# A change to a kernel

A Trainium2 kernel in raw Bass. Each change is traced through the code before it is run; then its result is given, and at the end why.

## The inputs

From the reference program:

~~~python
D_MODEL = 1024
BATCH = 1
SEQ = 512
DEPTH = 2
A_HEAD_DIM = 64
A_Q_HEADS = 8
A_KV_HEADS = 2
WINDOW = 128
ROPE_THETA = 10000.0
B_HEADS = 4
B_HEAD_DIM = 128
B_CONV = 4
B_CHUNK = 64
LRU_WIDTH = D_MODEL
LRU_BLOCKS = 4
LRU_CONV = 4
LRU_C = 8.0
D_FF = 4 * D_MODEL
A_Q_W = A_Q_HEADS * A_HEAD_DIM
A_KV_W = A_KV_HEADS * A_HEAD_DIM
B_W = B_HEADS * B_HEAD_DIM
HYB_SPLITS = (A_Q_W, A_KV_W, A_KV_W, 3 * B_W, B_W, B_HEADS, B_HEADS)
HYB_PROJ = A_Q_W + 2 * A_KV_W + 4 * B_W + 2 * B_HEADS
MIX_W = A_Q_W + B_W
N_HYB = (DEPTH + 1) // 2
N_REC = DEPTH // 2
DN_ALPHA = (2 * DEPTH) ** 0.25
DN_BETA = (8 * DEPTH) ** -0.25
LN_EPS = 1e-5
NORM_EPS = 1e-6
HEAD_DIM = 64
A_GROUPS = ((128, 1), (512, 4), (2048, 16))
A_HEADS_PER_GROUP = 4
A_HEADS = A_HEADS_PER_GROUP * len(A_GROUPS)
A_WIDTH = A_HEADS * HEAD_DIM
B_HEADS_2 = D_MODEL // HEAD_DIM
B_WIDTH = B_HEADS_2 * HEAD_DIM
N_A = DEPTH // 2
N_B = DEPTH - N_A
D_FF_2 = 2816
CONV_W = 3
ROPE_DIM = HEAD_DIM // 4
BLK = 128
def setup_inputs(seed=0):
    out = dict(first_inputs(seed))
    for name, value in second_inputs(seed + 1).items():
        if name != "x":
            out[name + "_2"] = value
    return out
def setup_inputs(seed=0):
    import zlib
    import numpy as np
    out = dict(_drawn_inputs(seed))
    spreads = {}
    factors = {'hyb_sinks': 26.336,
     'hyb_a_log': 3.104,
     'hyb_norm_w': 23.337,
     'rec_b_a': 51.386,
     'rec_b_x': 8.0,
     'conv_b_2': 4.932}
    for name, (base, spread) in spreads.items():
        noise = np.random.default_rng([zlib.crc32(name.encode()), seed]).standard_normal(out[name].shape)
        drawn = base * np.exp(spread * noise) if base else spread * noise
        out[name] = __import__('jax').numpy.asarray(drawn.astype(out[name].dtype))
    for name, factor in factors.items():
        out[name] = (out[name] * factor).astype(out[name].dtype)
    return out
~~~

## The kernel

This version passes the check below. Parts that the changes do not touch are left out, as marked.

~~~python
import numpy as np
import concourse.bass as bass
from concourse import mybir
from contextlib import ExitStack
F = mybir.dt.float32
R = mybir.dt.float32r
B16 = mybir.dt.bfloat16
ACT = mybir.ActivationFunctionType
ALU = mybir.AluOpType
AXX = mybir.AxisListType.X
T = 512
ALPHA = 4 ** 0.25
NRAW, NW = 3, 4
VEC_SIZES = [
    ("ln1g", 16), ("ln1b", 16), ("ln2g", 16), ("ln2b", 16), ("ng", 64), ("kvn", 8),
    ("hcw", 48), ("hnw", 1), ("sink", 8), ("alog", 1), ("dtb", 1),
    ("rcw", 32), ("rcb", 8), ("rba", 8), ("rbx", 8), ("lam", 8),
    ("bf", 1), ("fcw", 264), ("fcb", 88),
# ... lines 19 to 25 left out
SMALL = ["ident", "onesd", "ones", "rot1", "rot2", "causal"]
C0 = [("cos", 512), ("sin", 512), ("mi", 128), ("ms", 128), ("lv", 896), ("sel", 512), ("slide", 256)]
C2 = [("cos", 512), ("sin", 512), ("dil1", 256), ("dil3", 128), ("sel2", 256)]
def places(parts):
    at, out = 0, {}
    for name, k in parts:
        out[name] = (at, k)
# ... lines 33 to 38 stand in the diff
        out = []
        for q in range(4):
            out += [(f"w1_{l}", q * 8 + m, 8) for m in range(8)]
            out += [(f"w2_{l}", q * 8 + m, 8) for m in range(8)]
        return out
    def ffn(l):
        out = []
        for q, n in enumerate((8, 8, 6)):
            out += [(f"up_{l}", 2 * (q * 8 + i) + s, 8) for i in range(n) for s in range(2)]
            out += [(f"dn{n}_{l}", (q * 8 if n == 8 else 0) + m, n) for m in range(8)]
        return out
    plan += mlp(0)
    plan += [("rin", i, 8) for i in range(8)] + [("rwg", i, 8) for i in range(4)]
    plan += [("rin", i, 8) for i in range(8, 16)]
    plan += [("rwo", i, 8) for i in range(8)]
# ... lines 54 to 60 stand in the diff
class Signal:
    def __init__(self, sem):
        self.sem, self.n, self.value = sem, 0, {}
    def at(self, key, by=1):
        self.n += by
        self.value[key] = self.n
        return self.sem, by
class Lane:
    def __init__(self, e):
        self.e, self.met = e, {}
    def wait_ge(self, signal, key):
        if self.e is COUNT:
            return
        value = signal.value[key]
        if self.met.get(signal, 0) < value:
            self.met[signal] = value
            self.e.wait_ge(signal.sem, value)
class Count:
    def then_inc(self, sem, by):
        return self
# ... lines 81 to 86 left out
def build_program(nc, D):
    with ExitStack() as ctx:
        def sb(name, shape, dt=F):
            return ctx.enter_context(nc.sbuf_tensor(name, shape, dt))
        signals = []
        def signal(name):
            signals.append(Signal(ctx.enter_context(nc.semaphore("s_" + name))))
            return signals[-1]
# ... lines 95 to 97 left out
        X = sb("X", [128, 8, T])
        with nc.sbuf_tensor("XH", [128, 8, T], R) as XH, nc.sbuf_tensor("XL", [128, 8, T], R) as XL:
            pass
        XF = sb("XF", [128, 16, T])
        Y = sb("Y", [128, 8, T])
        TM = sb("TM", [128, 8, T])
        VEC = sb("VEC", [128, NVEC])
        CST = sb("CST", [128, len(SMALL) * 128])
        COL = sb("COL", [128, 256])
        identb = sb("IDB", [128, 128], B16)[:, :]
        causal = sb("CSL", [128, 128], B16)[:, :]
        with nc.sbuf_tensor("H", [128, 32, T], R) as H:
            pass
        AR = sb("AR", [128, 32, T])
        PS = [ctx.enter_context(nc.psum_tensor(f"ps{i}", [128, T], F)) for i in range(8)]
        cst = {n: CST[:, 128 * i:128 * i + 128] for i, n in enumerate(SMALL)}
        ident, ones, onesd = cst["ident"], cst["ones"], cst["onesd"]
        EPS5, EPS6 = COL[:, 254:255], COL[:, 255:256]
        S1, S2, RS = TM[:, 0, :], TM[:, 1, :], TM[:, 2, :]
        XHS, XLS = [XH[:, k, :] for k in range(8)], [XL[:, k, :] for k in range(8)]
        Yf = Y[:, :, :].rearrange("p a b -> p (a b)")
        ARf = AR[:, :, :].rearrange("p a b -> p (a b)")
        at0, n0 = places(C0)
        at2, n2 = places(C2)
        def vec(name, i=0, n=1, lo=0, hi=128):
            a = VEC_AT[name] + i
            return VEC[lo:hi, a:a + n]
        def c_of(base, at, name, lo=0, hi=128):
            a, k = at[name]
            return base[lo:hi, a:a + k]
        def c0(name, lo=0, hi=128):
            return c_of(Yf, at0, name, lo, hi)
        def c2(name, lo=0, hi=128):
            return c_of(ARf[:, 18 * T:], at2, name, lo, hi)
        def f32(ap):
            return ap.bitcast(F)
        def sl(i):
            return AR[:, i, :]
        def run(steps, n=None):
            while n is None or n > 0:
                if next(steps, "end") == "end":
                    break
                n = None if n is None else n - 1
        PLAN = plan_units()
        UNIT = {}
        for u, (name, at, kb) in enumerate(PLAN):
# ... lines 144 to 153 left out
        w_hi, w_lo, unit_done = signal("w_hi"), signal("w_lo"), signal("unit")
        def load_weights(sp, g):
# ... lines 156 to 162 left out
            if g >= NRAW:
                _, _, _, _, before, m = GROUPS[g - NRAW]
                sp.wait_ge(w_lo, before + m - 1)
            sp.e.dma_start(dst, src).then_inc(*raw[g % NRAW].at(g, 16))
        def split_hi(act, upto):
            for u in range(act.units, min(upto, len(PLAN))):
                (g, k), n, s = GROUP_OF[u], PLAN[u][2] * 128, u % NW
                if u == 0:
                    act.wait_ge(raw_first, 0)
                else:
                    act.wait_ge(raw[g % NRAW], g)
                if u >= NW:
                    act.wait_ge(unit_done, u - NW)
                act.e.activation(WH[:, s, 0:n], RAW[:, g % NRAW, k, 0:n], ACT.Copy).then_inc(*w_hi.at(u))
            act.units = max(act.units, min(upto, len(PLAN)))
        def split_lo(dve, upto):
            for u in range(dve.units, min(upto, len(PLAN))):
                (g, k), n, s = GROUP_OF[u], PLAN[u][2] * 128, u % NW
                dve.wait_ge(w_hi, u)
                dve.e.tensor_tensor(WL[:, s, 0:n], RAW[:, g % NRAW, k, 0:n], f32(WH[:, s, 0:n]),
                                    ALU.subtract).then_inc(*w_lo.at(u))
            dve.units = max(dve.units, min(upto, len(PLAN)))
        def split_for(split, lane, us, i, beside=0):
            if i == 0 and beside:
                split(lane, us[0] + NW)
            split(lane, us[i] + NW + (1 if i < beside else 0))
        def claim(pe, b):
            for taken, key in pe.until.pop(b, []):
                pe.wait_ge(taken, key)
# ... lines 192 to 197 left out
        def unit(pe, u, b, xh, xl, ready, fill=None):
            kb = PLAN[u][2]
            claim(pe, b)
            pe.wait_ge(w_lo, u)
            for k in range(kb):
                pe.wait_ge(*ready[k])
                mm = three(pe, PS[b][:, :], u, k, xh[k], xl[k], k == 0, k == kb - 1)
                if k == kb - 1:
                    mm.then_inc(*unit_done.at(u))
                if fill:
                    fill(k)
        def beside(pe, us, banks, xh, xl, ready):
            kb = PLAN[us[0]][2]
            for k in range(kb):
                for u, b in zip(us, banks):
                    if k == 0:
                        claim(pe, b)
                        pe.wait_ge(w_lo, u)
                    pe.wait_ge(*ready[k])
                    mm = three(pe, PS[b][:, :], u, k, xh[k], xl[k], k == 0, k == kb - 1)
                    if k == kb - 1:
                        mm.then_inc(*unit_done.at(u))
                    if (k, u) != (kb - 1, us[-1]):
                        yield
        def unit_tok(pe, us, banks, ready, strided, fill=None):
# ... lines 223 to 229 left out
            for t in range(4):
                c = w * (t % (4 // n))
                out = PS[banks[t * n // 4]][:, c:c + w]
                for k in range(8):
# ... lines 234 to 238 left out
                    mm = pe.e.matmul(out, XL[:, k, tk], wh, start=False, stop=False)
                    if n == 2 and t == 3 and k == 7:
                        mm.then_inc(*unit_done.at(us[0]))
                    mm = pe.e.matmul(out, XH[:, k, tk], wl, start=False, stop=k == 7)
                    if t == 3 and k == 7:
                        mm.then_inc(*unit_done.at(us[-1]))
                    if fill and k % 2:
                        fill(4 * t + k // 2)
        def busy(pe, n):
            for _ in range(n):
                pe.e.matmul(PS[7][:, 0:128], ident, ident, start=True, stop=True)
        def ready_of(stage, n=8):
            return [(x_lo, (stage, k)) for k in range(n)]
        x_in = [signal(f"x_in{m}") for m in range(8)]
        c_vec, c_cst, c_c0, c_c2 = signal("c_vec"), signal("c_cst"), signal("c_c0"), signal("c_c2")
        eps_set, const_b = signal("eps"), signal("const_b")
        x_hi, x_lo, x_mix, x_norm = signal("x_hi"), signal("x_lo"), signal("x_mix"), signal("x_norm")
        ev_act, ev_dve, act_own, dve_own = signal("ev_act"), signal("ev_dve"), signal("act_own"), signal("dve_own")
        st_sq, st_s2, st_s1, st_s1d, st_sum = [signal("st_" + n) for n in ("sq", "s2", "s1", "s1d", "sum")]
        st_m2, st_var, st_r = signal("st_m2"), signal("st_var"), signal("st_r")
        ln_c, ln_p, rs_sq, rs_sum = signal("ln_c"), signal("ln_p"), signal("rs_sq"), signal("rs_sum")
        gate_act, gate_dve, gate_pool = signal("gate_act"), signal("gate_dve"), signal("gate_pool")
        cv_act, cv_dve = signal("cv_act"), signal("cv_dve")
        rp_in, rp_rot, rp_sin, rp_cos, rp_out = [signal("rp_" + n) for n in ("in", "rot", "sin", "cos", "out")]
        nm_sq, nm_sum, nm_ln, nm_rs, nm_out = [signal("nm_" + n) for n in ("sq", "sum", "ln", "rs", "out")]
        at_s, at_mx, at_m, at_x, at_r, at_n = [signal("at_" + n) for n in ("s", "mx", "m", "x", "r", "n")]
        at_t, at_e, at_o, at_out = [signal("at_" + n) for n in ("t", "e", "o", "out")]
# ... lines 266 to 272 stand in the diff
            act.wait_ge(*ready)
            if m == 0:
                if n:
                    act.wait_ge(st_r, n - 1)
                act.e.activation(S2, y, ACT.Square).then_inc(*st_sq.at((n, 0)))
# ... lines 278 to 280 left out
            act.e.activation(TM[:, 6 + m % 2, :], y, ACT.Square).then_inc(*st_sq.at((n, m)))
        def stat_dve(dve, n, m, y, mean):
            if m:
# ... lines 284 to 286 left out
                dve.e.tensor_tensor(S2, S2, TM[:, 6 + m % 2, :], ALU.add).then_inc(*st_s2.at((n, m)))
            if mean and m == 7:
                dve.wait_ge(st_s1, (n, 6))
                dve.e.tensor_tensor(S1, S1, y, ALU.add).then_inc(*st_s1d.at(n))
        def stat_pool(pool, n, m, y, ready):
            if m == 7:
                return
            pool.wait_ge(*ready)
# ... lines 295 to 331 left out
        LN = [("ln1", 0, ("hwo",), "mlp0"), ("ln2", 0, ("mlp", 0, 3), "rin"),
# ... lines 333 to 344 left out
        def layer_norm_dve(dve, n):
            _, _, mix, stage = LN[n]
            stats_end_dve(dve, n)
            for i in range(10):
# ... lines 349 to 354 left out
                if 0 <= m and n < 3:
                    dve.wait_ge(x_norm, (n, m))
                    dve.e.tensor_tensor(XL[:, m, :], X[:, m, :], f32(XH[:, m, :]), ALU.subtract).then_inc(*x_lo.at((stage, m)))
        def layer_norm_pool(pool, n):
            for i in range(8):
                t = TM[:, 3 + i % 3, :]
                pool.wait_ge(ln_c, (n, i))
                pool.wait_ge(st_r, n)
                pool.e.tensor_tensor(t, t, RS, ALU.mult).then_inc(*ln_p.at((n, i)))
        def layer_norm_act(act, n):
            name, l, _, stage = LN[n]
            stats_end_act(act, n, True)
            for m in range(8):
                t = TM[:, 3 + m % 3, :]
                g, b = vec(name + "g", 8 * l + m), vec(name + "b", 8 * l + m)
                act.wait_ge(ln_p, (n, m))
                if n < 3:
                    act.wait_ge(unit_done, UNIT[READ_BEFORE[stage]][-1])
                    act.e.activation(XH[:, m, :], t, ACT.Identity, bias=b, scale=g).then_inc(*x_hi.at((stage, m)))
                act.e.activation(X[:, m, :], t, ACT.Identity, bias=b, scale=g).then_inc(*x_norm.at((n, m)))
                if n == 3:
                    act.wait_ge(x_norm, (n, m))
                    if m > 1:
                        act.wait_ge(rs_sum, ("ln", m - 2))
                    act.e.activation(TM[:, 6 + m % 2, :], X[:, m, :], ACT.Square).then_inc(*rs_sq.at(("ln", m)))
            if n == 3:
# ... lines 381 to 387 stand in the diff
                    if i > 2:
                        dve.wait_ge(x_lo, (stage, i - 3))
                    dve.wait_ge(st_r, r)
                    dve.wait_ge(*X_FROM[stage][i])
                    dve.e.scalar_tensor_tensor(TM[:, 3 + i % 3, :], X[:, i, :], vec(gname, gi + i), RS,
                                               ALU.mult, ALU.mult).then_inc(*ln_c.at((stage, i)))
                m = i - 2
                if 0 <= m:
                    dve.wait_ge(x_hi, (stage, m))
                    dve.e.tensor_tensor(XL[:, m, :], TM[:, 3 + m % 3, :], f32(XH[:, m, :]),
                                        ALU.subtract).then_inc(*x_lo.at((stage, m)))
        def rms_apply_act(act, stage):
            for m in range(8):
                act.wait_ge(unit_done, UNIT[LAST_OF_XH[stage]][-1])
                act.wait_ge(ln_c, (stage, m))
                act.e.activation(XH[:, m, :], TM[:, 3 + m % 3, :], ACT.Copy).then_inc(*x_hi.at((stage, m)))
        def rms_add_dve(dve, n, gi, on_pool, each=None):
            for i in range(10):
                if i < 8:
                    t = TM[:, 3 + i % 3, :]
                    dve.wait_ge(st_r, n)
                    if i > 2:
                        dve.wait_ge(*X_ADDED[n][i - 3])
                    dve.e.scalar_tensor_tensor(t, Y[:, i, :], vec("ng", gi + i), RS, ALU.mult, ALU.mult).then_inc(*ln_c.at((n, "y", i)))
                    if i not in on_pool:
                        dve.wait_ge(ln_c, (n, "y", i))
                        dve.e.tensor_tensor(X[:, i, :], X[:, i, :], t, ALU.add).then_inc(*x_mix.at((("add", n), i)))
                if each and i > 1:
                    each(i - 2)
        def rms_add_pool(pool, n, on_pool):
            for i in on_pool:
                pool.wait_ge(ln_c, (n, "y", i))
# ... lines 420 to 426 stand in the diff
                pe.wait_ge(rs_sq, (n, m))
                pe.e.matmul(PS[6][:, :], onesd, TM[:, 6 + m % 2, :], start=m == 0, stop=m == 7).then_inc(*rs_sum.at((n, m)))
            busy(pe, 12)
            pe.until[6] = [(st_r, (n, "x"))]
        def rms_squares_act(act, n, m):
            act.wait_ge(*X_ADDED[n][m])
            if m > 1:
                act.wait_ge(rs_sum, (n, m - 2))
            act.e.activation(TM[:, 6 + m % 2, :], X[:, m, :], ACT.Square).then_inc(*rs_sq.at((n, m)))
        def rms_end_act(act, n):
            act.wait_ge(rs_sum, (n, 7))
            act.wait_ge(ln_c, (n, "y", 7))
            rstd_act(act, RS, PS[6][:, :], 1.0, EPS6, ("rstd", n, "x")).then_inc(*st_r.at((n, "x")))
        def rms_add_on_pe(pe, n, stage):
            steps = beside(pe, UNIT[stage][:3], (0, 1, 2), XHS, XLS, ready_of(stage))
            claim(pe, 6)
            for m in range(8):
                run(steps, 3 if m < 7 else None)
                pe.wait_ge(rs_sq, (n, m))
                pe.e.matmul(PS[6][:, :], onesd, TM[:, 6 + m % 2, :], start=m == 0, stop=m == 7).then_inc(*rs_sum.at((n, m)))
            pe.until[6] = [(st_r, (n, "x"))]
        def rms_add_on_dve(dve, n, gi, gj, stage):
            def low(m):
                dve.wait_ge(x_hi, (stage, m))
# ... lines 451 to 503 left out
        def softplus_act(act, own, out, x, tmp, ready):
            u, w, l, d = tmp
            act.wait_ge(*ready)
            act.e.activation(u, x, ACT.Abs).then_inc(*gate_act.at((own, "abs")))
            yield
            act.wait_ge(gate_act, (own, "abs"))
            act.e.activation(u, u, ACT.Exp, scale=-1.0).then_inc(*gate_act.at((own, "exp")))
            yield
            yield
            act.wait_ge(gate_dve, (own, "w"))
            act.e.activation(l, w, ACT.Ln).then_inc(*gate_act.at((own, "ln")))
            yield
            for _ in range(6):
                yield
        def softplus_dve(dve, own, out, x, tmp):
# ... lines 519 to 555 left out
        def rope_act(act, key, u, b, dst, scale, view=lambda bank: bank):
# ... lines 557 to 567 left out
        class Attention:
            def __init__(self, tag, jobs, sbanks, tbanks, lse=False):
                self.tag, self.jobs, self.sbanks, self.tbanks, self.lse = tag, jobs, sbanks, tbanks, lse
            def scores(self, i):
                return PS[self.sbanks[i % len(self.sbanks)]][:, 0:self.jobs[i]["nk"]]
            def turned(self, i):
                return PS[self.tbanks[i % len(self.tbanks)]]
        def acol(i, k):
            return COL[:, 8 * (i % 3) + k:8 * (i % 3) + k + 1]
        def attention_pe(pe, a, out_free):
            tag, jobs, ns, nt = a.tag, a.jobs, len(a.sbanks), len(a.tbanks)
            n = len(jobs)
            def scores(i):
                j = jobs[i]
                nk, w = j["nk"], j["mask"].shape[1]
# ... lines 583 to 590 left out
            for i in range(n + 3):
                t = i - 2
                if 0 <= t < n:
# ... lines 594 to 599 left out
                    for x in range(nb):
                        mm = pe.e.transpose(a.turned(t)[:, 128 * x:128 * x + 128], TM[:, t % 3, 128 * x:128 * x + 128], ident)
# ... lines 602 to 645 left out
        def attention_act(act, a, then):
            tag, jobs, n = a.tag, a.jobs, len(a.jobs)
            for i in range(n + 3):
                t = i - 2
                if 0 <= t < n:
                    nk = jobs[t]["nk"]
                    if t > 1:
                        act.wait_ge(at_o, (tag, t - 2))
                    act.wait_ge(at_t, (tag, t))
                    act.e.activation(TM[:, 3 + t % 2, 0:nk], a.turned(t)[:, 0:nk], ACT.Copy).then_inc(*at_e.at((tag, t)))
                if i < n:
                    j = jobs[i]
                    if i > 2:
                        act.wait_ge(at_t, (tag, i - 3))
                    act.wait_ge(at_m, (tag, i))
                    exp = act.e.activation(TM[:, i % 3, 0:j["nk"]], a.scores(i), ACT.Exp, bias=acol(i, 0), accum_out=acol(i, 1))
                    if "sink" in j:
                        exp = act.e.activation(acol(i, 2), j["sink"], ACT.Exp, bias=acol(i, 0))
                    exp.then_inc(*at_x.at((tag, i)))
                if 0 <= i - 3 < n:
                    then(i - 3)
                yield
        def mix_out_pe(pe, name, n, nk, banks, ahead=None):
# ... lines 669 to 901 left out
        AHEAD_BANKS = {"hwo": (4, 5, 6), "woa": (4, 5, 6), "wob": (3, 4, 5)}
        QKV, Z, QA = [sl(i) for i in range(12)], [sl(12 + i) for i in range(4)], [sl(16 + i) for i in range(4)]
        KA, VA, GR, BR = sl(20), sl(21), sl(22), sl(23)
# ... lines 905 to 1230 left out
            dve.e.tensor_tensor(c_, P, e_, ALU.mult).then_inc(*did.at("at"))
# ... lines 1232 to 1253 left out
                dve.e.tensor_tensor(f_, f_, P, ALU.subtract).then_inc(*did.at(("T", lv)))
# ... lines 1255 to 1267 left out
                    dve.e.tensor_copy(sn, P[:, 128:256]).then_inc(*did.at(("S", c)))
# ... lines 1269 to 1271 left out
                    dve.e.scalar_tensor_tensor(sn, so, gl[:, c:c + 1], P[:, 128:256], ALU.mult, ALU.add).then_inc(*did.at(("S", c)))
# ... lines 1273 to 1325 left out
            def out_free(i):
                j = window_jobs[i]["j"]
                if j:
                    pe.wait_ge(x_lo, ("hwo", j - 1))
                else:
                    claim(pe, 7)
# ... lines 1332 to 1343 left out
            def then(i):
                j = window_jobs[i]["j"]
                if i % 8 == 7:
                    act.wait_ge(at_o, ("win", i))
                    act.e.activation(XH[:, j, :], PS[7][:, :], ACT.Copy).then_inc(*x_hi.at(("hwo", j)))
# ... lines 1349 to 1351 left out
            def then(i):
                j = window_jobs[i]["j"]
                if i % 8 == 7:
                    dve.wait_ge(x_hi, ("hwo", j))
                    dve.e.tensor_tensor(XL[:, j, :], PS[7][:, :], f32(XH[:, j, :]), ALU.subtract).then_inc(*x_lo.at(("hwo", j)))
# ... lines 1357 to 1526 left out
        DQ, DK, DV = [sl(i) for i in range(6)], [sl(6 + i) for i in range(6)], [sl(12 + i) for i in range(6)]
        LC, NM = COL[:, 32:80], COL[:, 80:128]
# ... lines 1529 to 1540 left out
        QKV_UNITS = qkv_units()
# ... lines 1542 to 1549 left out
        DIL = [(0, (0, 1)), (0, (2, 3)), (1, (0, 1)), (1, (2, 3))] + [(jb, (0, 1, 2, 3)) for jb in range(2, 6)]
# ... lines 1551 to 1571 left out
        def dil_col(base, d, hp, n, count=1):
# ... lines 1573 to 1700 left out
        def v_pair_act(act, dst, us, banks):
            act.wait_ge(unit_done, us[1])
            if us[0] % NW > us[1] % NW:
                dst = dst[::-1]
            for i, b in enumerate(banks):
                src = PS[b][:, :].rearrange("p (t n c) -> p t n c", t=2, n=2)
                for n in range(2):
                    v = act.e.activation(dst[n][:, 256 * i:256 * i + 256].rearrange("p (t c) -> p t c", t=2), src[:, :, n, :], ACT.Copy)
            v.then_inc(*ev_act.at(us[1]))
        def dil_exp_act(act, d):
            blocks, _ = dil_blocks(d)
            for hp in range(2):
# ... lines 1713 to 1715 left out
                for n, cols, *_ in blocks:
                    e = act.e.activation(dil_p(d, hp)[:, cols], PS[4 + hp][:, cols], ACT.Exp,
                                         bias=dil_col(NM, d, hp, n), accum_out=dil_col(LC, d, hp, n))
# ... lines 1719 to 1760 left out
        def dil_max_dve(dve, d):
            jb, ns = DIL[d]
            blocks, width = dil_blocks(d)
            for hp in range(2):
# ... lines 1765 to 1768 left out
                else:
                    dve.e.reduce_max(dil_col(NM, d, hp, ns[0], len(ns)), PS[4 + hp][:, :].rearrange("p (a b) -> p a b", a=len(ns)),
                                     AXX, negate=True).then_inc(*dl_m.at((d, hp)))
        def dilated_in_dve(dve):
            us0 = UNIT["qkv"]
            def rope(i):
                _, _, what, jb = QKV_UNITS[i]
# ... lines 1776 to 1845 left out
        def dilated_mix_pe(pe):
            pe.until[4], pe.until[5], pe.until[6] = [[(dl_r, ("sum", g))] for g in range(3)]
            ahead = beside(pe, UNIT["woa"][:3], AHEAD_BANKS["woa"], XHS[:6], XLS[:6], ready_of("woa", 6))
            for jb in range(6):
# ... lines 1850 to 1857 left out
                for d in [d for d in range(8) if DIL[d][0] == jb]:
                    for n, cols, q, k, k0 in dil_blocks(d)[0]:
                        nb = (cols.stop - cols.start) // 128
                        for x in range(nb):
                            for hp in range(2):
                                lo = 64 * hp
                                pe.wait_ge(dl_e, (d, hp))
                                c = k0 + x
                                mm = pe.e.matmul(PS[b][lo:lo + 64, q], DV[jb][:, 128 * c + lo:128 * c + lo + 64],
# ... lines 1867 to 1877 left out
        def dilated_mix_act(act):
            def take(jb):
                act.wait_ge(dl_o, jb)
                act.e.activation(apart(DQ[jb], jb), beside4(PS[jb % 2][:, :], jb), ACT.Copy).then_inc(*dl_v.at(jb))
            take(0)
            for jb in range(6):
# ... lines 1884 to 1888 left out
                act.e.activation(XH[:, jb, :], DQ[jb], ACT.Copy).then_inc(*x_hi.at(("woa", jb)))
                if jb == 2:
                    split_hi(act, UNIT["woa"][0] + NW)
        def dilated_mix_dve(dve):
            for jb in range(6):
                dve.wait_ge(dl_w, jb)
                dve.wait_ge(dl_v, jb)
                dve.e.tensor_tensor(DQ[jb], DQ[jb], PS[2 + jb % 2][:, :], ALU.mult).then_inc(*dl_y.at(jb))
                dve.wait_ge(x_hi, ("woa", jb))
# ... lines 1898 to 2051 stand in the diff
            mix_out_pe(pe, "hwo", 0, 8, AHEAD_BANKS["hwo"], hybrid_mix_pe(pe))
            layer_norm_pe(pe, 0)
            mlp_pe(pe, 0)
            layer_norm_pe(pe, 1)
            recurrent_pe(pe)
# ... lines 2057 to 2061 left out
            mix_y_pe(pe, "woa", 4, 6, dilated_mix_pe(pe))
            stats_end_pe(pe, 4, False)
            rms_add_on_pe(pe, 4, "up_0")
# ... lines 2065 to 2073 left out
        def scalar_engine(act):
# ... lines 2075 to 2086 left out
            rms_apply_act(act, "qkv")
            dilated_in_act(act)
            dilated_mix_act(act)
            mix_y_act(act, "woa", 4, 6)
            stats_end_act(act, 4, False)
            rms_add_on_act(act, 4, 16, "up_0")
            ffn_act(act, 0, 5)
            stats_end_act(act, 5, False)
# ... lines 2095 to 2101 stand in the diff
            stats_end_act(act, 6, False)
            rms_add_on_act(act, 6, 48, "up_1")
            ffn_act(act, 1, 7)
            stats_end_act(act, 7, False)
        def vector_engine(dve):
# ... lines 2107 to 2109 left out
            mix_out_dve(dve, "hwo", 0, AHEAD_BANKS["hwo"], lambda m: (x_in[m], 0))
# ... lines 2111 to 2117 left out
            layer_norm_dve(dve, 3)
            rms_apply_dve(dve, "qkv", "ng", 0, "ln")
            dilated_in_dve(dve)
            dilated_mix_dve(dve)
            mix_y_dve(dve, "woa", 4)
# ... lines 2123 to 2129 stand in the diff
            rms_add_on_dve(dve, 6, 40, 48, "up_1")
            ffn_dve(dve, 1, 7)
            rms_add_dve(dve, 7, 56, ON_POOL[7])
        def gpsimd_engine(pool):
            start_pool(pool)
# ... lines 2135 to 2170 left out
        def _(eng):
            sync_engine(lane(eng))
        @block.tensor
        def _(eng):
            tensor_engine(lane(eng))
        @block.scalar
        def _(eng):
            scalar_engine(lane(eng))
        @block.vector
        def _(eng):
            vector_engine(lane(eng))
        @block.gpsimd
        def _(eng):
# ... lines 2184 to 2238 left out
def kernel(**inputs):
# ... lines 2240 to 2243 left out
    I = {k: _np.asarray(v) for k, v in inputs.items()}
# ... lines 2245 to 2256 left out
    qa, ka, va, qkv, z, be, al = _np.split(w, [512, 640, 768, 2304, 2816, 2820], axis=1)
# ... lines 2258 to 2291 left out
    def at(v, lo):
        out = _np.zeros((128, 1), f)
        out[lo:lo + v.shape[0], 0] = v
        return out
    V = dict(
# ... lines 2297 to 2315 left out
~~~

## The check

Each version is built for the chip and then run in the instruction-level simulator with its race detector on. The run must end, and the outputs must be finite and agree with the reference within bounds. A version can fail by a data race, a semaphore race, a deadlock, NaN or inf, wrong values, a read of memory that it has not written, or a refusal by the build. The simulator fills memory that was never written with NaN and refuses most reads of bytes that still belong to an earlier tile.

## Change 1, to the kernel above

~~~diff
--- before.py
+++ after.py
@@ -33,6 +33,7 @@
         at += k
     return out, at
 QKV_ORDER = [0, 1, 12, 13, 2, 9, 14, 15, 10, 11, 16, 17, 3, 4, 5, 6, 7, 8]
+KVF_ORDER = [0, 1, 2, 3, 4, 11, 12, 5, 6, 13, 14, 7, 8, 15, 16, 9, 10]
 def plan_units():
     plan = [("hyb", i, 8) for i in range(23)] + [("hwo", i, 8) for i in range(8)]
     def mlp(l):
@@ -54,7 +55,7 @@
     plan += mlp(1)
     plan += [("qkv", i, 8) for i in QKV_ORDER] + [("woa", i, 6) for i in range(8)]
     plan += ffn(0)
-    plan += [("kvf", i, 8) for i in range(17)] + [("wqb", i, 8) for i in range(8)]
+    plan += [("wqb", i, 8) for i in range(8)] + [("kvf", i, 8) for i in KVF_ORDER]
     plan += [("wob", i, 8) for i in range(8)]
     plan += ffn(1)
     return plan
@@ -266,7 +267,7 @@
         d_pe, d_act = [signal(f"d_pe{h}") for h in range(4)], [signal(f"d_act{h}") for h in range(4)]
         d_dve, d_pool = [signal(f"d_dve{h}") for h in range(4)], [signal(f"d_pool{h}") for h in range(4)]
         pe_own, pool_own = signal("pe_own"), signal("pool_own")
-        fox_in, out_done = signal("fox_in"), signal("out_done")
+        fox_in, out_done = [signal(f"fox_in{i}") for i in range(3)], signal("out_done")
         def tables(act):
             act.e.preload_act_table_set("natural_log_exp_and_others")
         def stat_act(act, n, m, y, ready):
@@ -381,7 +382,7 @@
                 act.wait_ge(rs_sum, ("ln", 7))
                 rstd_act(act, RS, PS[6][:, :], 1.0, EPS6, ("rstd", "ln")).then_inc(*st_r.at("ln"))
         X_FROM = {"qkv": [(x_norm, (3, m)) for m in range(8)]}
-        LAST_OF_XH = {"qkv": "w1_1", "up_0": "woa", "kvf": "up_0", "wqb": "kvf", "up_1": "wob"}
+        LAST_OF_XH = {"qkv": "w1_1", "up_0": "woa", "wqb": "up_0", "kvf": "wqb", "up_1": "wob"}
         def rms_apply_dve(dve, stage, gname, gi, r):
             for i in range(10):
                 if i < 8:
@@ -420,7 +421,7 @@
                 pool.e.tensor_tensor(X[:, i, :], X[:, i, :], TM[:, 3 + i % 3, :], ALU.add).then_inc(*ln_p.at((n, "add", i)))
         ON_POOL = {4: (2, 4, 6), 5: (1, 3, 5), 6: (2, 4, 6), 7: (1, 3, 5)}
         X_ADDED = {n: [(ln_p, (n, "add", i)) if i in ON_POOL[n] else (x_mix, (("add", n), i)) for i in range(8)] for n in ON_POOL}
-        X_FROM["kvf"] = X_FROM["wqb"] = X_ADDED[5]
+        X_FROM["wqb"] = X_ADDED[5]
         def rms_sums_pe(pe, n):
             claim(pe, 6)
             for m in range(8):
@@ -1898,154 +1899,273 @@
                 dve.e.tensor_tensor(XL[:, jb, :], DQ[jb], f32(XH[:, jb, :]), ALU.subtract).then_inc(*x_lo.at(("woa", jb)))
                 if jb == 2:
                     split_lo(dve, UNIT["woa"][0] + NW)
-        QZ, KC, FV = [sl(i) for i in range(16)], [sl(16 + i) for i in range(16)], [Y[:, i, :] for i in range(8)]
-        CR, ONE, NC = TM[0:16, 6, :], TM[0:16, 7, :], TM[0:16, 0, :]
+        FQ, FK, FV = [sl(i) for i in range(8)], [sl(8 + i) for i in range(8)], [Y[:, i, :] for i in range(8)]
+        GAINED = [sl(16 + i) for i in range(8)]
+        CUM = ARf[:, 26 * T:30 * T].bitcast(B16).rearrange("p (j t) -> p j t", j=8)
+        PIECE = ARf[0:16, 30 * T:30 * T + 768].bitcast(B16).rearrange("p (i t) -> p i t", i=3)
+        ONEB = ARf[:, 30 * T + 768:30 * T + 832].bitcast(B16)
+        CR, ONE = TM[0:16, 6, :], TM[0:16, 7, :]
         FROW = [TM[0:16, 3, :], TM[0:16, 4, :], TM[0:16, 5, :], TM[0:16, 0, :], TM[0:16, 1, :]]
+        fx_s, fx_m, fx_x, fx_r, fx_n = [signal("fx_" + n) for n in ("s", "m", "x", "r", "n")]
+        fx_t, fx_e, fx_o, fx_v = [signal("fx_" + n) for n in ("t", "e", "o", "v")]
         def kvf_units():
             us, out, i = UNIT["kvf"], [], 0
-            for what in ["f", 0, 1, "v0", "v2", "v4", "v6"] + list(range(2, 8)):
-                n = 2 if str(what)[0] == "v" else 1
-                out.append((us[i:i + n], [(i + x) % 4 for x in range(n)], what))
+            for what, jb in [("f", 0)] + [(c, 2 * g + x) for g in range(4) for c, x in (("k", 0), ("k", 1), ("vv", 0))]:
+                n = 2 if what == "vv" else 1
+                out.append((us[i:i + n], [(i + x) % 4 for x in range(n)], what, jb))
                 i += n
             return out
+        KVF_UNITS = kvf_units()
+        def places_of(i):
+            return 0 if i < 3 else 16 if KVF_UNITS[i][2] == "vv" else 8
+        FOX = [(jb, n) for jb in range(8) for n in range(4)]
+        FOX_AT = [at + 3 * n for at in (10, 23, 36, 49, 62, 76, 90, 102) for n in range(4)]
+        def fox_p(s, hp):
+            return TM[:, (2 * s + hp) % 6, :]
+        def fox_pt(s, hp, x=None):
+            jb, n = FOX[s]
+            at = (16 + 5 * (jb % 2)) * T + 1280 * hp + 64 * n * (n + 1)
+            return ARf[:, at:at + 128 * (n + 1)] if x is None else ARf[:, at + 128 * x:at + 128 * x + 128]
+        def fox_scores_pe(pe, s):
+            jb, n = FOX[s]
+            nk = 128 * (n + 1)
+            for hp in range(2):
+                lo = 64 * hp
+                if s:
+                    pe.wait_ge(fx_x, (s - 1, hp))
+                else:
+                    claim(pe, 4 + hp)
+                pe.e.matmul(PS[4 + hp][:, 0:nk], ONEB[lo:lo + 3, :], CUM[lo:lo + 3, jb, 0:nk], start=True, stop=False)
+            for hp in range(2):
+                pe.e.matmul(PS[4 + hp][:, nk - 128:nk], identb, causal, start=False, stop=False)
+            pe.wait_ge(ev_act, UNIT["kvf"][KVF_AT["k", jb]])
+            for hp in range(2):
+                lo = 64 * hp
+                pe.e.matmul(PS[4 + hp][:, 0:nk], FQ[jb][lo:lo + 64, 128 * n:128 * n + 128], FK[jb][lo:lo + 64, 0:nk],
+                            start=False, stop=True).then_inc(*fx_s.at((s, hp)))
+        KVF_AT = {(what, jb): us[0] - UNIT["kvf"][0] for us, _, what, jb in KVF_UNITS}
+        def fox_turn_pe(pe, s, hp):
+            _, n = FOX[s]
+            if (s, hp) == (0, 0):
+                claim(pe, 7)
+            else:
+                pe.wait_ge(fx_e, (s, 0) if hp else (s - 1, 1))
+            pe.wait_ge(fx_n, (s, hp))
+            for x in range(n + 1):
+                mm = pe.e.transpose(PS[7][:, 128 * x:128 * x + 128], fox_p(s, hp)[:, 128 * x:128 * x + 128], ident)
+            mm.then_inc(*fx_t.at((s, hp)))
+        def fox_out_pe(pe, jb, ns):
+            if ns[0] == 0:
+                if jb:
+                    pe.wait_ge(fx_v, jb - 1)
+                else:
+                    claim(pe, 6)
+            pe.wait_ge(ev_act, UNIT["kvf"][KVF_AT["vv", jb - jb % 2] + 1])
+            for n in ns:
+                s = 4 * jb + n
+                for x in range(n + 1):
+                    for hp in range(2):
+                        lo = 64 * hp
+                        pe.wait_ge(fx_e, (s, hp))
+                        mm = pe.e.matmul(PS[6][lo:lo + 64, 128 * n:128 * n + 128], FV[jb][:, 128 * x + lo:128 * x + lo + 64],
+                                         fox_pt(s, hp, x), start=x == 0, stop=x == n)
+            if ns[-1] == 3:
+                mm.then_inc(*fx_o.at(jb))
+        def fox_steps_pe(pe):
+            pe.wait_ge(pool_own, "ones")
+            for i in range(3):
+                pe.wait_ge(fox_in[i], 1)
+            place = 0
+            for s, (jb, n) in enumerate(FOX):
+                while place < FOX_AT[s]:
+                    yield
+                    place += 1
+                if s > 1:
+                    fox_turn_pe(pe, s - 2, 0)
+                fox_scores_pe(pe, s)
+                yield
+                place += 1
+                if s > 1:
+                    fox_turn_pe(pe, s - 2, 1)
+                if 0 < jb < 7 and n > 1:
+                    fox_out_pe(pe, jb - 1, (0, 1, 2) if n == 2 else (3,))
+            while place < 112:
+                yield
+                place += 1
+            for s in (30, 31):
+                for hp in range(2):
+                    fox_turn_pe(pe, s, hp)
         def fox_in_pe(pe):
-            ready = ready_of("kvf")
-            run(beside(pe, UNIT["kvf"][:3], (0, 1, 2), XHS, XLS, ready))
-            for us, banks, what in kvf_units():
-                if len(us) == 2:
-                    unit_tok(pe, us, banks, ready, False)
-                elif us[0] >= UNIT["kvf"][3]:
-                    unit(pe, us[0], banks[0], XHS, XLS, ready)
-                for b in banks:
-                    pe.until[b] = [(ev_act, us[-1])]
             wqb, ready = UNIT["wqb"], ready_of("wqb")
             run(beside(pe, wqb[:3], (0, 1, 2), XHS, XLS, ready))
             for i, u in enumerate(wqb):
                 if i >= 3:
                     unit(pe, u, i % 4, XHS, XLS, ready)
-                pe.until[i % 4] = [(ev_act, u), (ev_dve, u)]
+                pe.until[i % 4] = [(ev_act, u)]
+            ready, steps = ready_of("kvf"), fox_steps_pe(pe)
+            for i, (us, banks, what, jb) in enumerate(KVF_UNITS):
+                fill = (lambda k: run(steps, 1)) if i > 2 else None
+                if what == "vv":
+                    unit_tok(pe, us, banks, ready, False, fill)
+                else:
+                    unit(pe, us[0], banks[0], XHS, XLS, ready, fill)
+                for b in banks:
+                    pe.until[b] = [(ev_act, us[-1])]
+            run(steps)
+        def fox_exp_act(act, s):
+            _, n = FOX[s]
+            nk = 128 * (n + 1)
+            for hp in range(2):
+                act.wait_ge(fx_m, (s, hp))
+                if s > 2:
+                    act.wait_ge(fx_t, (s - 3, hp))
+                act.e.activation(fox_p(s, hp)[:, 0:nk], PS[4 + hp][:, 0:nk], ACT.Exp, bias=fox_col(s, hp, 0),
+                                 accum_out=fox_col(s, hp, 1)).then_inc(*fx_x.at((s, hp)))
+        def fox_col(s, hp, k):
+            at = 32 + 8 * (s % 3) + 4 * hp + k
+            return COL[:, at:at + 1]
+        def fox_keep_act(act, s, hp):
+            _, n = FOX[s]
+            act.wait_ge(fx_t, (s, hp))
+            act.e.activation(fox_pt(s, hp), PS[7][:, 0:128 * (n + 1)], ACT.Copy).then_inc(*fx_e.at((s, hp)))
+        def fox_take_act(act, jb):
+            act.wait_ge(fx_o, jb)
+            act.e.activation(FQ[jb], PS[6][:, :], ACT.Copy).then_inc(*fx_v.at(jb))
+        def fox_steps_act(act):
+            place = 0
+            for s, (jb, n) in enumerate(FOX):
+                while place < FOX_AT[s]:
+                    yield
+                    place += 1
+                if 1 < jb and n == 0:
+                    fox_take_act(act, jb - 2)
+                if s > 1:
+                    fox_keep_act(act, s - 2, 0)
+                fox_exp_act(act, s)
+                yield
+                place += 1
+                if s > 1:
+                    fox_keep_act(act, s - 2, 1)
+            while place < 112:
+                yield
+                place += 1
+            for s in (30, 31):
+                for hp in range(2):
+                    fox_keep_act(act, s, hp)
         def fox_in_act(act):
-            gates = softplus_act(act, "f", FROW[0], FROW[0], FROW[1:5], (gate_dve, "-f"))
-            for us, banks, what in kvf_units():
-                u = us[0]
-                if what == "f":
-                    split_for(split_hi, act, UNIT["kvf"], 0, 3)
-                    act.wait_ge(unit_done, u)
-                    act.e.activation(FROW[0], PS[banks[0]][0:16, :], ACT.Identity, bias=vec("bf", 0, 1, 0, 16)).then_inc(*ev_act.at(u))
-                elif len(us) == 2:
-                    v = int(what[1])
-                    if v == 0:
-                        run(gates, 2)
-                    split_hi(act, u + NW)
-                    v_pair_act(act, FV[v:v + 2], us, banks)
-                    split_hi(act, us[1] + NW)
-                    if v < 4:
-                        run(gates, 4)
-                    if v == 4:
-                        run(gates)
-                else:
-                    split_for(split_hi, act, UNIT["kvf"], u - UNIT["kvf"][0], 3)
-                    act.wait_ge(unit_done, u)
-                    act.e.activation(KC[2 * what], PS[banks[0]][:, :], ACT.Copy).then_inc(*ev_act.at(u))
             rms_apply_act(act, "wqb")
             for i, u in enumerate(UNIT["wqb"]):
                 split_for(split_hi, act, UNIT["wqb"], i, 3)
-                if i == 0:
-                    act.wait_ge(pool_own, "zero q")
                 act.wait_ge(unit_done, u)
-                act.e.activation(QZ[2 * i][0:64, :], PS[i % 4][0:64, :], ACT.Copy, scale=0.125).then_inc(*ev_act.at(u))
+                act.e.activation(FQ[i], PS[i % 4][:, :], ACT.Copy, scale=0.125).then_inc(*ev_act.at(u))
+            for m in range(8):
+                act.wait_ge(ln_c, ("kvf", m))
+                act.e.activation(XH[:, m, :], GAINED[m], ACT.Copy).then_inc(*x_hi.at(("kvf", m)))
+            gates = softplus_act(act, "f", FROW[0], FROW[0], FROW[1:5], (gate_dve, "-f"))
+            steps = fox_steps_act(act)
+            for i, (us, banks, what, jb) in enumerate(KVF_UNITS):
+                split_hi(act, us[0] + NW)
+                run(steps, places_of(i))
+                if what == "f":
+                    act.wait_ge(unit_done, us[0])
+                    act.e.activation(FROW[0], PS[banks[0]][0:16, :], ACT.Identity, bias=vec("bf", 0, 1, 0, 16)).then_inc(*ev_act.at(us[0]))
+                    run(gates)
+                elif what == "k":
+                    act.wait_ge(unit_done, us[0])
+                    act.e.activation(FK[jb], PS[banks[0]][:, :], ACT.Copy).then_inc(*ev_act.at(us[0]))
+                else:
+                    v_pair_act(act, FV[jb:jb + 2], us, banks)
+                    split_hi(act, us[1] + NW)
+            run(steps)
+        def fox_max_dve(dve, s):
+            _, n = FOX[s]
+            for hp in range(2):
+                dve.wait_ge(fx_s, (s, hp))
+                dve.e.reduce_max(fox_col(s, hp, 0), PS[4 + hp][:, 0:128 * (n + 1)], AXX, negate=True).then_inc(*fx_m.at((s, hp)))
+        def fox_norm_dve(dve, s):
+            _, n = FOX[s]
+            for hp in range(2):
+                p = fox_p(s, hp)[:, 0:128 * (n + 1)]
+                dve.wait_ge(fx_x, (s, hp))
+                dve.e.reciprocal(fox_col(s, hp, 2), fox_col(s, hp, 1)).then_inc(*fx_r.at((s, hp)))
+                dve.wait_ge(fx_r, (s, hp))
+                dve.e.tensor_scalar(p, p, fox_col(s, hp, 2), None, ALU.mult).then_inc(*fx_n.at((s, hp)))
+        def fox_steps_dve(dve):
+            place = 0
+            for s in range(32):
+                while place < FOX_AT[s]:
+                    yield
+                    place += 1
+                if s:
+                    fox_norm_dve(dve, s - 1)
+                fox_max_dve(dve, s)
+            while place < 112:
+                yield
+                place += 1
+            fox_norm_dve(dve, 31)
+        def gate_pieces_dve(dve):
+            dve.e.memset(ONE, 1.0).then_inc(*gate_dve.at("one"))
+            dve.wait_ge(gate_dve, ("f", "out"))
+            dve.wait_ge(gate_dve, "one")
+            dve.e.tensor_tensor_scan(CR, ONE, FROW[0], 0.0, ALU.mult, ALU.add).then_inc(*gate_dve.at("c"))
+            dve.wait_ge(gate_dve, "c")
+            for i in range(3):
+                dve.e.tensor_copy(PIECE[:, i, :], CR).then_inc(*gate_dve.at(("piece", i)))
+                dve.wait_ge(gate_dve, ("piece", i))
+                if i < 2:
+                    dve.e.tensor_tensor(CR, CR, PIECE[:, i, :], ALU.subtract).then_inc(*gate_dve.at(("rest", i)))
+                    dve.wait_ge(gate_dve, ("rest", i))
         def fox_in_dve(dve):
-            gates = softplus_dve(dve, "f", FROW[0], FROW[0], FROW[1:5])
-            for us, banks, what in kvf_units():
-                u = us[0]
-                if what == "f":
-                    split_for(split_lo, dve, UNIT["kvf"], 0, 3)
-                    dve.wait_ge(ev_act, u)
-                    dve.e.tensor_scalar(FROW[0], FROW[0], -1.0, None, ALU.mult).then_inc(*gate_dve.at("-f"))
-                elif len(us) == 2:
-                    v = int(what[1])
-                    if v == 0:
-                        run(gates, 2)
-                    split_lo(dve, us[1] + NW)
-                    if v < 4:
-                        run(gates, 4)
-                    if v == 4:
-                        run(gates)
-                        dve.e.memset(ONE, 1.0).then_inc(*gate_dve.at("one"))
-                        dve.wait_ge(gate_dve, ("f", "out"))
-                        dve.wait_ge(gate_dve, "one")
-                        dve.e.tensor_tensor_scan(CR, ONE, FROW[0], 0.0, ALU.mult, ALU.add).then_inc(*gate_dve.at("c"))
-                        dve.wait_ge(gate_dve, "c")
-                        dve.e.tensor_scalar(NC, CR, -1.0, None, ALU.mult).then_inc(*gate_dve.at("-c"))
-                else:
-                    split_for(split_lo, dve, UNIT["kvf"], u - UNIT["kvf"][0], 3)
             rms_apply_dve(dve, "wqb", "ng", 32, (5, "x"))
             for i, u in enumerate(UNIT["wqb"]):
                 split_for(split_lo, dve, UNIT["wqb"], i, 3)
-                if i == 0:
-                    dve.wait_ge(pool_own, "zero q")
-                dve.wait_ge(unit_done, u)
-                dve.e.tensor_scalar(QZ[2 * i + 1][64:128, :], PS[i % 4][64:128, :], 0.125, None, ALU.mult).then_inc(*ev_dve.at(u))
+                dve.e.scalar_tensor_tensor(GAINED[i], X[:, i, :], vec("kvn", i), RS, ALU.mult, ALU.mult).then_inc(*ln_c.at(("kvf", i)))
+            for m in range(8):
+                dve.wait_ge(x_hi, ("kvf", m))
+                dve.e.tensor_tensor(XL[:, m, :], GAINED[m], f32(XH[:, m, :]), ALU.subtract).then_inc(*x_lo.at(("kvf", m)))
+            gates = softplus_dve(dve, "f", FROW[0], FROW[0], FROW[1:5])
+            steps = fox_steps_dve(dve)
+            for i, (us, banks, what, jb) in enumerate(KVF_UNITS):
+                split_lo(dve, us[0] + NW)
+                run(steps, places_of(i))
+                if what == "f":
+                    dve.wait_ge(ev_act, us[0])
+                    dve.e.tensor_scalar(FROW[0], FROW[0], -1.0, None, ALU.mult).then_inc(*gate_dve.at("-f"))
+                    run(gates)
+                    gate_pieces_dve(dve)
+                elif what == "vv":
+                    split_lo(dve, us[1] + NW)
+            run(steps)
         def fox_in_pool(pool):
             pool.wait_ge(unit_done, UNIT["dn6_0"][-1])
-            pool.e.memset(AR[:, 0:16, :], 0.0).then_inc(*pool_own.at("zero q"))
-            for i in range(8):
-                pool.wait_ge(ev_act, UNIT["kvf"][1 + i if i < 2 else 9 + i])
-                pool.e.tensor_copy(KC[2 * i + 1], KC[2 * i]).then_inc(*pool_own.at(("k", i)))
-            pool.wait_ge(gate_dve, "-c")
-            pool.wait_ge(pool_own, ("k", 7))
-            for par, lo in ((0, 64), (1, 0)):
-                hs = slice(par, 16, 2)
-                pool.e.dma_start(AR[lo:lo + 1, 16 + par:32:2, :], CR[hs, :]).then_inc(*fox_in.at(("k", par), 16))
-                pool.e.dma_start(AR[lo + 1:lo + 2, 16 + par:32:2, :], ONE[hs, :]).then_inc(*fox_in.at(("k1", par), 16))
-                pool.e.dma_start(AR[lo:lo + 1, par:16:2, :], ONE[hs, :]).then_inc(*fox_in.at(("q1", par), 16))
-                pool.e.dma_start(AR[lo + 1:lo + 2, par:16:2, :], NC[hs, :]).then_inc(*fox_in.at(("q", par), 16))
-        fox_jobs = []
-        for jb in range(8):
-            for hp in range(2):
-                h, lo = 2 * jb + hp, 64 * hp
-                for n in range(4):
-                    nk = 128 * (n + 1)
-                    fox_jobs.append(dict(
-                        q=QZ[h][:, 128 * n:128 * n + 128], k=KC[h][:, 0:nk], nk=nk, mask=causal,
-                        v=[FV[jb][:, 128 * c + lo:128 * c + lo + 64] for c in range(n + 1)],
-                        out=PS[jb % 3][lo:lo + 64, 128 * n:128 * n + 128], jb=jb))
-        foxes = Attention("fox", fox_jobs, (3, 4, 5), (6, 7))
+            pool.e.memset(ONEB, 1.0).then_inc(*pool_own.at("ones"))
+            for i in range(3):
+                pool.wait_ge(gate_dve, ("piece", i))
+                for par in range(2):
+                    at = 64 * par + i
+                    pool.e.dma_start(CUM[at:at + 1, :, :], PIECE[par:16:2, i, :]).then_inc(*fox_in[i].at(par, 16))
         def fox_mix_pe(pe):
-            def out_free(i):
-                jb = fox_jobs[i]["jb"]
-                if jb > 2:
-                    pe.wait_ge(x_lo, ("wob", jb - 3))
-                else:
-                    claim(pe, jb)
-            pe.wait_ge(fox_in, ("q", 1))
-            pe.wait_ge(ev_dve, UNIT["wqb"][7])
-            pe.wait_ge(ev_act, UNIT["wqb"][7])
-            run(attention_pe(pe, foxes, out_free))
+            for b in (4, 5):
+                pe.until[b] = [(fx_x, (31, b - 4))]
+            pe.until[7] = [(fx_e, (31, 1))]
+            for jb in (6, 7):
+                fox_out_pe(pe, jb, (0, 1, 2, 3))
+            pe.until[6] = [(fx_v, 7)]
             ahead = beside(pe, UNIT["wob"][:3], AHEAD_BANKS["wob"], XHS, XLS, ready_of("wob"))
-            for b in AHEAD_BANKS["wob"]:
-                pe.until[b] = [(at_x, ("fox", 63))]
-            for b in (6, 7):
-                pe.until[b] = [(at_e, ("fox", 63))]
             run(ahead, 21)
-            for jb in (5, 6, 7):
-                pe.until[jb % 3] = [(x_lo, ("wob", jb))]
             return ahead
         def fox_mix_act(act):
-            def then(i):
-                jb = fox_jobs[i]["jb"]
-                if i % 8 == 7:
-                    act.wait_ge(at_o, ("fox", i))
-                    act.e.activation(XH[:, jb, :], PS[jb % 3][:, :], ACT.Copy).then_inc(*x_hi.at(("wob", jb)))
-            run(attention_act(act, foxes, then))
+            act.wait_ge(unit_done, UNIT["kvf"][-1])
+            for jb in range(8):
+                if jb in (0, 1):
+                    fox_take_act(act, 6 + jb)
+                act.wait_ge(fx_v, jb)
+                act.e.activation(XH[:, jb, :], FQ[jb], ACT.Copy).then_inc(*x_hi.at(("wob", jb)))
             split_hi(act, UNIT["wob"][0] + NW)
         def fox_mix_dve(dve):
-            def then(i):
-                jb = fox_jobs[i]["jb"]
-                if i % 8 == 7:
-                    dve.wait_ge(x_hi, ("wob", jb))
-                    dve.e.tensor_tensor(XL[:, jb, :], PS[jb % 3][:, :], f32(XH[:, jb, :]), ALU.subtract).then_inc(*x_lo.at(("wob", jb)))
-            run(attention_dve(dve, foxes, then))
+            for jb in range(8):
+                dve.wait_ge(x_hi, ("wob", jb))
+                dve.e.tensor_tensor(XL[:, jb, :], FQ[jb], f32(XH[:, jb, :]), ALU.subtract).then_inc(*x_lo.at(("wob", jb)))
             split_lo(dve, UNIT["wob"][0] + NW)
         def tensor_engine(pe):
             hybrid_in_pe(pe)
@@ -2095,7 +2215,6 @@
             for m in range(8):
                 rms_squares_act(act, 5, m)
             rms_end_act(act, 5)
-            rms_apply_act(act, "kvf")
             fox_in_act(act)
             fox_mix_act(act)
             mix_y_act(act, "wob", 6, 8)
@@ -2123,7 +2242,6 @@
             rms_add_on_dve(dve, 4, 8, 16, "up_0")
             ffn_dve(dve, 0, 5)
             rms_add_dve(dve, 5, 24, ON_POOL[5])
-            rms_apply_dve(dve, "kvf", "kvn", 0, (5, "x"))
             fox_in_dve(dve)
             fox_mix_dve(dve)
             mix_y_dve(dve, "wob", 6)
~~~

### Trace

1. Hunks, in order.
 - `KVF_ORDER` and `plan_units`: `wqb` now precedes `kvf`, and kvf units are reordered.
 - `fox_in` becomes three semaphores.
 - `LAST_OF_XH` and `X_FROM`: kvf no longer goes through `rms_apply`.
 - Fox block: AR slots 0-7 are `FQ`, 8-15 `FK`, 16-23 `GAINED`, 16-25 `fox_pt`, 26-29 `CUM`, 30 `PIECE`/`ONEB`. TM 0-5 hold probabilities; COL 32-54 and banks 0-7 are used; nine `fx_` semaphores are new.
 - PE, ACT and DVE step generators are interleaved with kvf units; `fox_mix_*` is rewritten.
 - The two `rms_apply` kvf calls are removed.

2. Plan. The old order was f=0, k0,k1=1,2, v pairs=3..10, k2..k7=11..16. The new list 0 | 1,2,3,4 | 11,12,5,6 | 13,14,7,8 | 15,16,9,10 matches `KVF_UNITS` (f, then k,k,vv four times). Counts: 31+64+28+64+26+68=281, so wqb starts at 281 and kvf at 289. The vv pairs are 292, 296, 300, 304, slots 0 and 1 each time, so no wrap. Group formation is left out; `QKV_ORDER` already has jumps of this kind.

3. Views. CUM: 4·512 floats = 4096 bf16 = 8×512. PIECE: 768 floats = 3×512 bf16. ONEB: 64 floats = 128 bf16, ending at 30T+832, inside 32T. `fox_pt`: 1280 per head, 2560=5T per parity, so slots 16-20 and 21-25, below CUM. The prefix `64*n*(n+1)` is 0,128,384,768, right for blocks of 128(n+1).

4. Who frees AR? H was read by `dn6_0`. Pool waits `unit_done` for it. DVE writes GAINED after `st_r (5,"x")`, which follows Y and thus those units. ACT writes FQ after wqb's `unit_done`. Closed.

5. XH/XL reuse. ACT's kvf copy to XH follows its wait on wqb[7]'s `unit_done`; the Trainium skill states that matmuls complete in program order, so every read is over. DVE's XL write waits `x_hi ("kvf", m)`. GAINED waits `ln_c`; X was awaited in `rms_apply_dve`, and RS is TM 2, not yet touched. Could `fox_pt` overwrite GAINED early? The first keep waits `fx_t`, after PE waited `x_lo ("kvf",7)`. Closed.

6. Gates. FROW uses TM 3,4,5,0,1, whose wqb readers ended before kvf. ACT and DVE each run the softplus generator whole, meeting through their semaphores. Pieces: copy to bf16, subtract, three times, with a wait after each; three bf16 parts carry about 24 bits. All operands start at partition 0. Six DMAs put heads par, par+2... into row 64·par+i. Each `fox_in[i]` counts 16 and 32; PE waits key 1, 32, the full total of both DMAs. No partial count can satisfy it.

7. Mathematics. The old score had c[k] and −c[q]; the new one omits −c[q]. This is a constant along a softmax row, and the row maximum is subtracted. ONEB times CUM sums the three pieces. FQ carries 0.125. Rows lo:lo+64 pair head dims rightly. Values agree.

8. Score banks. The ones-matmul starts banks 4 and 5 over 0:nk, then the causal part and q·k accumulate onto set bits. Row tiles: head 0 at row 0 goes to bank 4, head 1 at row 64 to bank 5, so two disjoint row tiles never target one bank, which the skill warns against; the mask uses all rows. Bank reuse waits `fx_x (s-1, hp)`, and ACT's exp followed DVE's max. Closed.

9. Place counts. A k unit gives 8 fills, `unit_tok` 4 per t, so 16. i>2: 4·16+6·8=112, equal to the literal. ACT and DVE run `places_of(i)`, the same numbers. Each generator's first action is at the next whose place equals FOX_AT.

10. Trips. s=0, place 10, in vv0: PE waits ones and `fox_in` at the first fill; DVE and ACT completed gates in iteration 0, needing only unit f. No cycle. Scores(0), max(0), exp(0) into TM 0,1. s=2 at place 16: PE turn(0,0) waits `fx_n (0,0)`, made by DVE in step 1; ACT keep(0,0) waits that turn; a place later PE turn(0,1) waits `fx_e (0,0)`. Exp(3) into TM 0,1 waits `fx_t (0,hp)`; both turns belong to step 2. No engine waits for a later place.

11. Middle, jb=5 at 76: k5 is evicted by ACT at 64, so `ev_act` comes. fox_out(4) at n=2, place 83, needs vv4, evicted at 80. k4 at 56 against 62, k6 at 88 against 90, k7 at 96 against 102, vv2 at 48 against 55. No deadlock.

12. Weights. At iteration start ACT splits to us[0]+3, waiting `unit_done` us[0]−1; its own steps for that unit were already run, and `unit_done` precedes the last fill. DVE's `split_lo` waits the same iteration's `w_hi`, while ACT needs nothing later from it. The pair adds us[1]+NW after its steps. Loads wait older w_lo already made. Closed.

13. `fox_pt` reuse: jb=0's last read is fox_out at s=7; jb=2's first keep comes after turn(8,0) at step 10. PE order closes it. Bank 6: fox_out(jb) waits `fx_v (jb-1)`, taken by ACT at step n=0 of jb+1, before n=2. Column blocks run in sequence and the two heads lie in different quadrants, so `start` clears no open sum. FQ[jb] is overwritten only after `fx_o`, when its scores are over.

14. COL: column k of s reuses s−3. Max(s) follows norm(s−1), so exp(s−3) is done; accumulation into column 1 waits `fx_t (s-3)`, which follows the reciprocal. Bank 7: `fx_e` before every turn, claim at the first.

15. End. s=31 acts at place 111; the final runs do turn(29,1), 30, 31, the keeps, and norm(31). fox_out 6 and 7 follow on PE; ACT takes 6 and 7 in the first two trips, after waiting the last kvf `unit_done` for XH. out 7 waits `fx_v 6`, taken first. The 21 ahead steps need `x_lo` wob 0-6, made by DVE from FQ. Banks 3,4,5 are claimed through `ev_act` or `fx_x (31)`; bank 6 through `fx_v 7`. Stats later write TM 1 after ACT saw `fx_t (31,1)`. Closed.

16. Weighing. No fault follows from the printed lines. The riskiest access is `fox_pt` over GAINED and over the older pair, closed by `act.wait_ge(fx_t, (s, hp))` behind PE's `x_lo` waits and in-order matmuls. What remains is the left-out grouping code and `unit_tok`. The forecast is a pass.

Verdict before the run: it passes the check (chance of passing: 82 in 100).

### Result

The version passed the check.

## Why change 1 passed

A near version failed with a data race:

~~~text
RaceCondition: Single-core race (core 0)
READ(AR) without proper synchronization with prior op WRITE(AR) which is Activation instruction #1305, but this READ is only synchronized with Activation instructions through #1303.
Prior Instruction I-15674 : ACT Activation wait:S[s_fx_o]>=8 out=[dt.float32@AR_set+3584:[[16384, 128], [1, 512]]] in=[dt.float32@ps6_set:[[512, 128], [1, 512]], 0, 1, 0] func=ActivationFunctionType.Copy  update:S[s_fx_v]++1
Current Instruction I-15681 : ACT Activation out=[dt.float32r@XH_set+3584:[[4096, 128], [1, 512]]] in=[dt.float32@AR_set+3584:[[16384, 128], [1, 512]], 0, 1, 0] func=ActivationFunctionType.Copy  update:S[s_x_hi]++1
~~~

From that version to this one:

~~~diff
--- before.py
+++ after.py
@@ -2160,4 +2160,5 @@
                 if jb in (0, 1):
                     fox_take_act(act, 6 + jb)
+                act.wait_ge(fx_v, jb)
                 act.e.activation(XH[:, jb, :], FQ[jb], ACT.Copy).then_inc(*x_hi.at(("wob", jb)))
             split_hi(act, UNIT["wob"][0] + NW)
~~~

The weakest place is the tail of `fox_mix_act`. For `jb` 7, `fox_take_act` writes `FQ[7]` from bank 6 in the second trip, and the same engine reads `FQ[7]` in the last trip. The line that keeps it right is `act.wait_ge(fx_v, jb)`.

Without it, the message shows the pair: I-15674 waits `s_fx_o>=8`, writes AR at +3584 (7·512, so `FQ[7]`) and raises `s_fx_v`; I-15681 reads AR at +3584 into XH with no wait. The write is Activation #1305, while the read is ordered only through #1303.

The rule is the message's: issue order on one engine does not order a read after a write. The Trainium skill's Vector engine page agrees, measuring stale same-engine reads, a ScalarE accumulator case among them.

Earlier heads were already ordered indirectly. `fox_out_pe` for `jb` waits `fx_v` of `jb - 1`, and ACT's next take waits its `fx_o`. So waiting for `fx_o` of 7 covers the takes through 6, which likely is #1303. Only the last take has no successor, hence the failure at 7 alone.

The reuses of the probability tiles, of `fox_pt` and of banks 4, 5 and 7 are closed by `fx_t`, `fx_e` and `fx_x`, bank 6 by `fx_v`, and PE's first read of `CUM` by the full-count `fox_in` waits.

On a chip. No chip run of this version is shown, and a pass in the simulator leaves that open.

The trace in hindsight. The forecast was right, but step 15, which covered the tail, closed it without naming the line that the near version lacks. It says "ACT takes 6 and 7 in the first two trips" and never tests ACT's own read of `FQ[7]`.

Step 11 is false in one number: "vv2 at 48 against 55". `fox_out` for 2 runs at 49+6, plus one after the `yield`, so 56, counted as the 83 in that step is. The conclusion holds.

Two smaller statements are also false. Step 1 puts `PIECE` and `ONEB` in slot 30, but `PIECE` takes 768 floats and runs into slot 31, where `ONEB` lies. Step 6 says "copy to bf16, subtract, three times", but `if i < 2:` gives three copies and two subtractions. Neither changes a conclusion.

The 281 units, 112 fills, slots 16-25 and COL 32-54 recount correctly.

Step 2 left group formation open, and step 16 that and `unit_tok`; the pass settles them for the simulator only.

To carry over. When a change parks a result in SBUF and the same engine later copies it out, look for a completion wait before the read, especially for the last item, which no later cross-engine round trip orders.
